# A change to a kernel

A Trainium2 kernel in Tile. Each change is traced through the code before it is run; then its result is given, and at the end why.

## The inputs

From the reference program:

~~~python
D_MODEL = 1024
BATCH = 1
SEQ = 512
DEPTH = 1
CHUNK = 64
MIX_A_WIDTH = D_MODEL // 2
MIX_B_WIDTH = D_MODEL - MIX_A_WIDTH
A_GROUPS = 8
A_GROUP_DIM = MIX_A_WIDTH // A_GROUPS
A_BLOCK = 128
B_HEADS = 8
B_HEAD_DIM = MIX_B_WIDTH // B_HEADS
B_LEFT_CHUNKS = 8
B_BAND = (B_LEFT_CHUNKS + 1) * CHUNK
REL_CLIP = 128
PEER_HEADS = 8
PEER_NKEYS = 128
PEER_EXPERTS = PEER_NKEYS * PEER_NKEYS
PEER_QDIM = 256
PEER_HALF = PEER_QDIM // 2
PEER_TOPK = 16
PEER_TOKEN_BLOCK = 128
IN_COLS = 2 * MIX_A_WIDTH + 3 * MIX_B_WIDTH
EPS = 1e-6
NEG_INF = -1e30
kernel_name = "hybrid_gmlp_chunkattn_peer_block"
_drawn_inputs = setup_inputs
def setup_inputs(seed: int = 0) -> dict:
    key = jax.random.key(seed)
    ks = jax.random.split(key, 16)
    f32 = jnp.float32
    nrm = lambda k, shape, sc: jax.random.normal(k, shape, f32) * sc
    return {
        "x": nrm(ks[0], (BATCH, SEQ, D_MODEL), 1.0),
        "ln_mix_g": 1.0 + nrm(ks[1], (DEPTH, D_MODEL), 0.02),
        "w_in": nrm(ks[2], (DEPTH, D_MODEL, IN_COLS), D_MODEL ** -0.5),
        "gmlp_norm_g": 1.0 + nrm(ks[3], (DEPTH, MIX_A_WIDTH), 0.02),
        "gmlp_w_s": nrm(ks[4], (DEPTH, A_GROUPS, A_BLOCK, A_BLOCK), A_BLOCK ** -0.5),
        "gmlp_b_s": 1.0 + nrm(ks[5], (DEPTH, A_GROUPS, A_BLOCK), 0.1),
        "q_norm_g": 1.0 + nrm(ks[6], (DEPTH, B_HEAD_DIM), 0.02),
        "k_norm_g": 1.0 + nrm(ks[7], (DEPTH, B_HEAD_DIM), 0.02),
        "rel_bias": nrm(ks[8], (DEPTH, B_HEADS, 2 * REL_CLIP + 1), 0.1),
        "w_out": nrm(ks[9], (DEPTH, D_MODEL, D_MODEL), D_MODEL ** -0.5),
        "ln_ffn_g": 1.0 + nrm(ks[10], (DEPTH, D_MODEL), 0.02),
        "peer_w_query": nrm(ks[11], (DEPTH, D_MODEL, PEER_HEADS * PEER_QDIM), D_MODEL ** -0.5),
        "peer_sub_keys": nrm(ks[12], (DEPTH, PEER_HEADS, 2, PEER_NKEYS, PEER_HALF), PEER_HALF ** -0.5),
        "peer_u": nrm(ks[13], (DEPTH, PEER_EXPERTS, D_MODEL), D_MODEL ** -0.5),
        "peer_v": nrm(ks[14], (DEPTH, PEER_EXPERTS, D_MODEL), 0.1),
    }
def setup_inputs(seed=0):
    import zlib
    import numpy as np
    out = dict(_drawn_inputs(seed))
    spreads = {}
    factors = {'ln_mix_g': 3.742,
     'gmlp_norm_g': 23.152,
     'q_norm_g': 8.0,
     'k_norm_g': 8.0,
     'rel_bias': 23.138,
     'ln_ffn_g': 64.0,
     'gmlp_b_s': 3.573}
    for name, (base, spread) in spreads.items():
        noise = np.random.default_rng([zlib.crc32(name.encode()), seed]).standard_normal(out[name].shape)
        drawn = base * np.exp(spread * noise) if base else spread * noise
        out[name] = __import__('jax').numpy.asarray(drawn.astype(out[name].dtype))
    for name, factor in factors.items():
        out[name] = (out[name] * factor).astype(out[name].dtype)
    return out
~~~

## The kernel

This version passes the check below.

~~~python
import itertools
from contextlib import ExitStack
import concourse.bass as bass
import concourse.tile as tile
from concourse import mybir
from concourse.masks import make_identity
F32 = mybir.dt.float32
F32R = mybir.dt.float32r
BF16 = mybir.dt.bfloat16
I32 = mybir.dt.int32
U32 = mybir.dt.uint32
AF = mybir.ActivationFunctionType
ALU = mybir.AluOpType
AX = mybir.AxisListType
PSUM = bass.MemoryType.PSUM
DRAM = bass.MemoryType.DRAM
P = 128
D = 1024
S = 512
TT = S // P
KT = D // P
WA = 512
HB = 8
NH = 8
TOPK = 16
NK = 128
CH = 256
EPS = 1e-6
LOW = -3.0e38
NPAIR = [TOPK // (i + 1) for i in range(TOPK)]
NCAND = sum(NPAIR)
POFF = [sum(NPAIR[:i]) for i in range(TOPK)]
GT = 1
ND = TT - GT
T0 = GT * P
NDT = ND * P
NB = 128
BC = 2
NCHK = NB // BC
RAW, HI, LO, ROW = 3, 5, 5, 4
AHEAD = 20
FILL = 1
SLACK = 4
PRIO = 400
GB = 4
TC = 8
TG = 32
NG = NDT // TG
BH = 32
def bcast_rows(ap, n):
    return bass.AP(tensor=ap.tensor, offset=ap.offset, ap=[[0, P], [1, n]])
def hybrid_block(tc, x, ln1, w_in, gng, wsT, bsb, qkg, bias, w_out, ln2c, ln2, wq, skT, uT, ud, vd, out, dbg=None):
    nc = tc.nc
    dbg = dbg or {}
    ctx = ExitStack()
    with ctx:
        const = ctx.enter_context(tc.tile_pool(name="const", bufs=1))
        wst = ctx.enter_context(tc.tile_pool(name="wst", bufs=2))
        ps_u = ctx.enter_context(tc.tile_pool(name="ps_u", bufs=2, space=PSUM))
        ps_a = ctx.enter_context(tc.tile_pool(name="ps_a", bufs=6, space=PSUM))
        dram = ctx.enter_context(tc.tile_pool(name="dram", bufs=1, space=DRAM))
        def pu():
            return ps_u.tile([P, 512], F32, name="pu", tag="pu")
        def pa():
            return ps_a.tile([P, 512], F32, name="pa", tag="pa")
        def big(tag, dt, bufs):
            return wst.tile([P, 1024], dt, name=tag, tag=tag, bufs=bufs)
        ident = const.tile([P, P], F32, name="ident")
        make_identity(nc, ident)
        iota_k = const.tile([P, P], F32, name="iota_k")
        nc.gpsimd.iota(iota_k, pattern=[[1, P]], base=0, channel_multiplier=0,
                       allow_small_or_imprecise_dtypes=True)
        def load_split(src, **dims):
            raw = big("raw", F32, RAW)
            hi = big("hi", F32R, HI)
            lo = big("lo", F32R, LO)
            fold = (lambda v: v.rearrange("p (a b) -> p a b", **dims)) if dims else (lambda v: v)
            nc.sync.dma_start(fold(raw), src)
            nc.scalar.activation(hi, raw, AF.Copy)
            nc.vector.tensor_tensor(lo, raw, hi.bitcast(F32), op=ALU.subtract)
            return fold(hi), fold(lo)
        def chunk_of(w, c):
            n = 1024 // CH
            parts = [load_split(w[j * n * P:(j + 1) * n * P, c * CH:(c + 1) * CH]
                                .rearrange("(k p) n -> p k n", p=P), b=CH) for j in range(KT // n)]
            def at(k, cols=slice(0, CH)):
                return tuple(v[:, k % n, cols] for v in parts[k // n])
            return at
        def mm3(ps, lh, rh, first, last):
            nc.tensor.matmul(ps, lh[0], rh[0], start=first, stop=False)
            nc.tensor.matmul(ps, lh[0], rh[1], start=False, stop=False)
            nc.tensor.matmul(ps, lh[1], rh[0], start=False, stop=last)
        def rms_scale(pool, ss, n, w):
            r = pool.tile([P, w], F32, name="rstd", tag=f"rstd{w}", bufs=2)
            nc.vector.tensor_scalar(r, ss, 1.0 / n, EPS, op0=ALU.mult, op1=ALU.add)
            nc.scalar.activation(r, r, AF.Sqrt)
            nc.vector.reciprocal(r, r)
            return r
        def norm_transposed(pool, tiles, gcol, hi, lo, junk_pool):
            xs = []
            for t in range(TT):
                ss = junk_pool.tile([P, 1], F32, name="ss", tag="ss", bufs=4)
                junk = junk_pool.tile([P, D], BF16, name="junk", tag="junk", bufs=2)
                nc.scalar.activation(junk, tiles[t], AF.Square, accum_out=ss)
                r = rms_scale(junk_pool, ss, D, 1)
                xt = junk_pool.tile([P, D], F32, name="xs", tag="xs", bufs=4)
                nc.vector.tensor_scalar(xt, tiles[t], r, None, op0=ALU.mult)
                xs.append(xt)
            for k in range(KT):
                ps = pa()
                for t in range(TT):
                    nc.tensor.transpose(ps[:, t * P:(t + 1) * P], xs[t][:, k * P:(k + 1) * P], ident)
                nc.scalar.activation(hi[:, k, :], ps, AF.Copy, scale=gcol[:, k:k + 1])
                nc.vector.scalar_tensor_tensor(lo[:, k, :], ps, gcol[:, k:k + 1], hi[:, k, :].bitcast(F32),
                                               op0=ALU.mult, op1=ALU.subtract)
            return xs
        x_r = x.rearrange("(t p) d -> t p d", p=P)
        out_r = out.rearrange("(t p) d -> t p d", p=P)
        g1c = const.tile([P, KT], F32, name="g1c")
        nc.sync.dma_start(g1c, ln1)
        g2c = const.tile([P, KT], F32, name="g2c")
        nc.sync.dma_start(g2c, ln2c)
        qkgt = const.tile([P, 2], F32, name="qkgt")
        nc.sync.dma_start(qkgt, qkg)
        xm_ctx = ExitStack()
        xm = xm_ctx.enter_context(tc.tile_pool(name="xm", bufs=1))
        xh = xm.tile([P, KT, S], F32R, name="xh")
        xl = xm.tile([P, KT, S], F32R, name="xl")
        mh = xm.tile([P, KT, S], F32R, name="mh")
        ml = xm.tile([P, KT, S], F32R, name="ml")
        pre_ctx = ExitStack()
        pre = pre_ctx.enter_context(tc.tile_pool(name="pre", bufs=1))
        qkT = pre.tile([P, 8, S], F32, name="qkT")
        v_sb = [pre.tile([P, WA], F32, name=f"v_sb{t}") for t in range(TT)]
        vn = [pre.tile([P, WA], F32, name=f"vn{t}") for t in range(TT)]
        ugT = pre.tile([P, 4, S], F32, name="ugT")
        def token_major(col, evac):
            w = chunk_of(w_in, col // CH)
            for t in range(TT):
                ps = pu()
                tok = slice(t * P, (t + 1) * P)
                for k in range(KT):
                    mm3(ps[:, :CH], (xh[:, k, tok], xl[:, k, tok]), w(k), k == 0, k == KT - 1)
                evac(t, ps[:, :CH])
        with tc.tile_pool(name="prea", bufs=1) as prea:
            x_t = []
            for t in range(TT):
                xt = prea.tile([P, D], F32, name="x_t", tag="xq", bufs=4)
                nc.sync.dma_start(xt, x_r[t])
                x_t.append(xt)
            norm_transposed(prea, x_t, g1c, xh, xl, prea)
            qk = [prea.tile([P, D], F32, name="qk", tag="xq", bufs=4) for t in range(TT)]
            for c in range(4):
                token_major(2 * WA + c * CH,
                            lambda t, ps: nc.scalar.copy(qk[t][:, c * CH:(c + 1) * CH], ps))
            for t in range(TT):
                sq = prea.tile([P, D], F32, name="sq", tag="xs", bufs=4)
                nc.scalar.activation(sq, qk[t], AF.Square)
                ss = prea.tile([P, 16], F32, name="ssh", tag="ssh", bufs=2)
                nc.vector.reduce_sum(ss, sq.rearrange("p (h d) -> p h d", d=64), axis=AX.X)
                r = rms_scale(prea, ss, 64, 16)
                qn = prea.tile([P, D], F32, name="qn", tag="xs", bufs=4)
                nc.vector.tensor_tensor(qn.rearrange("p (h d) -> p h d", d=64),
                                        qk[t].rearrange("p (h d) -> p h d", d=64),
                                        r[:, :, None].to_broadcast([P, 16, 64]), op=ALU.mult)
                for half in range(2):
                    ps = pa()
                    for j in range(4):
                        nc.tensor.transpose(ps[:, j * P:(j + 1) * P],
                                            qn[:, (4 * half + j) * P:(4 * half + j + 1) * P], ident)
                    nc.scalar.activation(qkT[:, 4 * half:4 * half + 4, t * P:(t + 1) * P],
                                         ps.rearrange("p (j t) -> p j t", t=P), AF.Copy,
                                         scale=qkgt[:, half:half + 1])
            for c in range(2):
                token_major(4 * WA + c * CH,
                            lambda t, ps: nc.scalar.copy(v_sb[t][:, c * CH:(c + 1) * CH], ps))
        with tc.tile_pool(name="preb", bufs=1) as preb:
            wst_t = preb.tile([P, 8, P], F32, name="wst_t")
            nc.sync.dma_start(wst_t, wsT)
            nc.gpsimd.memset(wst_t[64:128, :, 0:64], 0.0)
            bst = preb.tile([P, 4, P], F32, name="bst")
            nc.sync.dma_start(bst, bsb)
            gngt = preb.tile([P, WA], F32, name="gngt")
            nc.gpsimd.dma_start(gngt, bcast_rows(gng, WA))
            def rows_of(h):
                return slice((h % 2) * 64, (h % 2) * 64 + 64)
            bts, pes, pTs, pvs = {}, {}, {}, {}
            def scores(h, t):
                if t == 0:
                    bt = preb.tile([P, S], F32, name="bt", tag="bt", bufs=2)
                    nc.sync.dma_start(bt, bias[h])
                    nc.gpsimd.memset(bt[0:64, 448:512], -1.0e30)
                    bts[h] = bt
                rows = rows_of(h)
                nk = (t + 1) * P
                ps = pa()
                nc.tensor.matmul(ps[:, :nk], qkT[rows, h // 2, t * P:(t + 1) * P],
                                 qkT[rows, 4 + h // 2, :nk], start=True, stop=True)
                sc = preb.tile([P, S], F32, name="sc", tag="sc", bufs=2)
                nc.vector.scalar_tensor_tensor(sc[:, :nk], ps[:, :nk], 0.125, bts[h][:, S - nk:],
                                               op0=ALU.mult, op1=ALU.add)
                st = preb.tile([P, 4], F32, name="st", tag="st", bufs=4)
                nc.vector.tensor_reduce(st[:, 0:1], sc[:, :nk], axis=AX.X, op=ALU.max, negate=True)
                pe = preb.tile([P, S], F32, name="pe", tag="pe", bufs=3)
                nc.scalar.activation(pe[:, :nk], sc[:, :nk], AF.Exp, bias=st[:, 0:1], accum_out=st[:, 1:2])
                nc.vector.reciprocal(st[:, 2:3], st[:, 1:2])
                nc.vector.tensor_scalar(pe[:, :nk], pe[:, :nk], st[:, 2:3], None, op0=ALU.mult)
                pes[h, t] = pe
            def transposed(h, t):
                pe = pes.pop((h, t))
                nk = (t + 1) * P
                pt = pa()
                for j in range(t + 1):
                    nc.tensor.transpose(pt[:, j * P:(j + 1) * P], pe[:, j * P:(j + 1) * P], ident)
                pT = preb.tile([P, S], F32, name="pT", tag="pT", bufs=2)
                nc.scalar.copy(pT[:, :nk], pt[:, :nk])
                pTs[h, t] = pT
            def values(h, t):
                if h % 2 == 0 and t == 0:
                    pvs[h // 2] = pa()
                pv = pvs[h // 2]
                pT = pTs.pop((h, t))
                for j in range(t + 1):
                    nc.tensor.matmul(pv[rows_of(h), t * P:(t + 1) * P], v_sb[j][:, h * 64:(h + 1) * 64],
                                     pT[:, j * P:(j + 1) * P], start=j == 0, stop=j == t)
                if h % 2 == 1 and t == TT - 1:
                    k = 4 + h // 2
                    nc.scalar.activation(mh[:, k, :], pv, AF.Copy)
                    nc.vector.tensor_tensor(ml[:, k, :], pv, mh[:, k, :].bitcast(F32), op=ALU.subtract)
            def gate_values():
                for c in range(2):
                    w = chunk_of(w_in, (WA + c * CH) // CH)
                    for t in range(TT):
                        ps = pu()
                        tok = slice(t * P, (t + 1) * P)
                        for k in range(KT):
                            mm3(ps[:, :CH], (xh[:, k, tok], xl[:, k, tok]), w(k), k == 0, k == KT - 1)
                        nc.scalar.activation(vn[t][:, c * CH:(c + 1) * CH], ps[:, :CH], AF.Gelu_apprx_tanh)
                        yield
                for t in range(TT):
                    ss = preb.tile([P, 1], F32, name="ss", tag="ss", bufs=4)
                    junk = preb.tile([P, WA], BF16, name="junk", tag="junk", bufs=2)
                    nc.scalar.activation(junk, vn[t], AF.Square, accum_out=ss)
                    r = rms_scale(preb, ss, WA, 1)
                    nc.vector.scalar_tensor_tensor(vn[t], vn[t], r, gngt, op0=ALU.mult, op1=ALU.mult)
            def gated():
                for c in range(2):
                    w = chunk_of(w_in, c)
                    for m in range(2):
                        ps = pu()
                        for k in range(KT):
                            mm3(ps, w(k, slice(m * P, (m + 1) * P)), (xh[:, k, :], xl[:, k, :]),
                                k == 0, k == KT - 1)
                            if k % 4 == 3:
                                yield
                        nc.scalar.activation(ugT[:, 2 * c + m, :], ps, AF.Gelu_apprx_tanh)
            def spatial():
                for t in range(TT):
                    ps = pa()
                    for g in range(8):
                        nc.tensor.matmul(ps[(g % 2) * 64:(g % 2) * 64 + 64, (g // 2) * P:(g // 2 + 1) * P],
                                         vn[t][:, g * 64:(g + 1) * 64], wst_t[:, g, :], start=True, stop=True)
                    a = preb.tile([P, 4, P], F32, name="a", tag="a", bufs=2)
                    nc.vector.tensor_tensor(a, ps.rearrange("p (g i) -> p g i", i=P), bst, op=ALU.add)
                    tok = slice(t * P, (t + 1) * P)
                    nc.vector.tensor_tensor(a, a, ugT[:, :, tok], op=ALU.mult)
                    nc.scalar.activation(mh[:, 0:4, tok], a, AF.Copy)
                    nc.vector.tensor_tensor(ml[:, 0:4, tok], a, mh[:, 0:4, tok].bitcast(F32), op=ALU.subtract)
                    yield
            for _ in itertools.chain(gate_values(), gated()):
                pass
            fill = spatial()
            steps = [(h, t) for h in range(HB) for t in range(TT)]
            for i in range(len(steps) + 3):
                if i < len(steps):
                    scores(*steps[i])
                if 0 <= i - 2 < len(steps):
                    transposed(*steps[i - 2])
                next(fill, None)
                if 0 <= i - 3 < len(steps):
                    values(*steps[i - 3])
            for _ in fill:
                pass
        pre_ctx.close()
        xbp = ctx.enter_context(tc.tile_pool(name="xbp", bufs=1, side="right"))
        xbh = xbp.tile([P, KT, S], F32R, name="xbh")
        xbl = xbp.tile([P, KT, S], F32R, name="xbl")
        x2d = dram.tile([TT, P, D], F32, name="x2d")
        xbd = dram.tile([P, D], F32, name="xbd")
        with tc.tile_pool(name="prec", bufs=1) as preb:
            x2 = []
            for t in range(TT):
                xt = preb.tile([P, D], F32, name="x2", tag="x2", bufs=TT)
                nc.sync.dma_start(xt, x_r[t])
                x2.append(xt)
            for c in range(D // CH):
                w = chunk_of(w_out, c)
                for t in range(TT):
                    ps = pu()
                    tok = slice(t * P, (t + 1) * P)
                    for k in range(KT):
                        mm3(ps[:, :CH], (mh[:, k, tok], ml[:, k, tok]), w(k), k == 0, k == KT - 1)
                    cs = slice(c * CH, (c + 1) * CH)
                    nc.vector.tensor_tensor(x2[t][:, cs], x2[t][:, cs], ps[:, :CH], op=ALU.add)
            for t in range(TT):
                nc.sync.dma_start(x2d[t], x2[t])
            g2row = preb.tile([P, D], F32, name="g2row")
            nc.gpsimd.dma_start(g2row, bcast_rows(ln2, D))
            xs = norm_transposed(preb, x2, g2c, xbh, xbl, preb)
            nc.vector.tensor_tensor(xs[0], xs[0], g2row, op=ALU.mult)
            nc.sync.dma_start(xbd, xs[0])
        xm_ctx.close()
        rt = ctx.enter_context(tc.tile_pool(name="rt", bufs=1))
        eidx = rt.tile([P, TT, NH * TOPK], F32, name="eidx")
        gate = rt.tile([P, TT, NH * TOPK], F32, name="gate")
        eint = rt.tile([P, NH * TOPK], I32, name="eint")
        hw = rt.tile([P, NH * TOPK], F32, name="hw")
        actp = ctx.enter_context(tc.tile_pool(name="actp", bufs=1, side="right"))
        acts = {}
        def first_product(c):
            act = actp.tile([P, BC, NDT], F32, name="act", tag="act", bufs=AHEAD + 1)
            for b in range(BC):
                hi, lo = load_split(uT[c * BC + b], b=P)
                ps = pu()
                for k in range(KT):
                    mm3(ps[:, :NDT], (hi[:, k, :], lo[:, k, :]),
                        (xbh[:, k, T0:], xbl[:, k, T0:]), k == 0, k == KT - 1)
                nc.scalar.activation(act[:, b, :], ps[:, :NDT], AF.Gelu_apprx_tanh)
            acts[c] = act
        routing = ExitStack()
        rq = routing.enter_context(tc.tile_pool(name="rq", bufs=1))
        bits = rq.tile([P, 6], U32, name="bits")
        for i in range(6):
            nc.vector.memset(bits[:, i:i + 1], 1 << i)
        def top16(val, pos, src, scratch):
            nc.vector.max(val[:, 0:8], src)
            nc.vector.max_index(pos[:, 0:8], val[:, 0:8], src)
            nc.vector.match_replace(scratch, val[:, 0:8], src, LOW)
            nc.vector.max(val[:, 8:16], scratch)
            nc.vector.max_index(pos[:, 8:16], val[:, 8:16], scratch)
        for h in range(NH):
            w = chunk_of(wq, h)
            skt = rq.tile([P, 2, NK], F32, name="skt", tag="skt", bufs=2)
            nc.sync.dma_start(skt, skT[:, 2 * h:2 * h + 2, :])
            top = rq.tile([P, 2, TT, 2, TOPK], F32, name="top", tag="top", bufs=2)
            pos = rq.tile([P, TT, 2, TOPK], U32, name="pos", tag="pos", bufs=2)
            for p2 in range(2):
                ps = pa()
                for k in range(KT):
                    mm3(ps, w(k, slice(p2 * P, (p2 + 1) * P)), (xbh[:, k, :], xbl[:, k, :]),
                        k == 0, k == KT - 1)
                qt = rq.tile([P, S], F32, name="qt", tag="qt", bufs=2)
                nc.scalar.copy(qt, ps)
                sp = pa()
                for t in range(TT):
                    nc.tensor.matmul(sp[:, t * P:(t + 1) * P], qt[:, t * P:(t + 1) * P],
                                     skt[:, p2, :], start=True, stop=True)
                sc = rq.tile([P, TT, NK], F32, name="scr", tag="scr", bufs=2)
                nc.scalar.copy(sc, sp.rearrange("p (t n) -> p t n", n=NK))
                for t in range(TT):
                    rep = rq.tile([P, NK], F32, name="rep", tag="rep", bufs=2)
                    top16(top[:, 0, t, p2, :], pos[:, t, p2, :], sc[:, t, :], rep)
            nc.vector.tensor_scalar(top[:, 1, :, 0, :], pos[:, :, 0, :], float(NK), None, op0=ALU.mult)
            nc.vector.tensor_copy(top[:, 1, :, 1, :], pos[:, :, 1, :])
            cand = rq.tile([P, 2, TT, NCAND], F32, name="cand", tag="cand", bufs=2)
            a = top.rearrange("p a t q r -> p (a t) q r")
            c = cand.rearrange("p a t n -> p (a t) n")
            for i in range(8):
                n = NPAIR[i]
                nc.vector.tensor_tensor(c[:, :, POFF[i]:POFF[i] + n], a[:, :, 1, 0:n],
                                        a[:, :, 0, i:i + 1].to_broadcast([P, 2 * TT, n]), op=ALU.add)
            nc.vector.tensor_tensor(c[:, :, POFF[8]:NCAND], a[:, :, 0, 8:16],
                                    a[:, :, 1, 0:1].to_broadcast([P, 2 * TT, 8]), op=ALU.add)
            best = rq.tile([P, TT, TOPK], F32, name="best", tag="best", bufs=2)
            bpos = rq.tile([P, TT, TOPK], U32, name="bpos", tag="bpos", bufs=2)
            for t in range(TT):
                rep = rq.tile([P, NCAND], F32, name="rep2", tag="rep2", bufs=2)
                top16(best[:, t, :], bpos[:, t, :], cand[:, 0, t, :], rep)
            mask = rq.tile([P, 6, TT * TOPK], U32, name="mask", tag="mask", bufs=1)
            nc.vector.tensor_tensor(mask, bpos.rearrange("p t k -> p (t k)")[:, None, :]
                                    .to_broadcast([P, 6, TT * TOPK]),
                                    bits[:, :, None].to_broadcast([P, 6, TT * TOPK]), op=ALU.bitwise_and)
            mask = mask.rearrange("p l (t k) -> p l t k", k=TOPK)
            tree = rq.tile([P, TT, TOPK, 32], F32, name="tree", tag="tree", bufs=1)
            nc.scalar.copy(tree, cand[:, 1, :, None, 0:32].to_broadcast([P, TT, TOPK, 32]))
            for i in reversed(range(6)):
                if i == 5:
                    n = NCAND - 32
                    other = cand[:, 1, :, None, 32:NCAND].to_broadcast([P, TT, TOPK, n])
                else:
                    n = 1 << i
                    other = tree[:, :, :, n:2 * n]
                nc.vector.copy_predicated(tree[:, :, :, 0:n],
                                          mask[:, i, :, :, None].to_broadcast([P, TT, TOPK, n]), other)
            hs = slice(h * TOPK, (h + 1) * TOPK)
            nc.vector.tensor_copy(eidx[:, :, hs], tree[:, :, :, 0])
            ex = rq.tile([P, TT, TOPK], F32, name="ex", tag="ex", bufs=2)
            nc.vector.tensor_tensor(ex, best, best[:, :, 0:1].to_broadcast([P, TT, TOPK]), op=ALU.subtract)
            nc.scalar.activation(ex, ex, AF.Exp)
            zs = rq.tile([P, TT], F32, name="zs", tag="zs", bufs=2)
            nc.vector.reduce_sum(zs, ex, axis=AX.X)
            nc.vector.reciprocal(zs, zs)
            nc.vector.tensor_tensor(gate[:, :, hs], ex, zs[:, :, None].to_broadcast([P, TT, TOPK]),
                                    op=ALU.mult)
            for _ in range(FILL):
                first_product(len(acts))
        nc.vector.tensor_copy(eint, eidx[:, 0, :])
        routing.close()
        if "eidx" in dbg:
            nc.sync.dma_start(dbg["eidx"], eidx)
            nc.sync.dma_start(dbg["gate"], gate)
        gd = dram.tile([NB // GB, P, NG, GB * TG], F32, name="gd")
        gp_ctx = ExitStack()
        gp = gp_ctx.enter_context(tc.tile_pool(name="gp", bufs=1))
        def gates_of(t):
            ei = gp.tile([P, NH * TOPK], I32, name="ei", tag="ei", bufs=1)
            ii = gp.tile([P, 2, NH * TOPK], I32, name="ii", tag="ii", bufs=1)
            ff = gp.tile([P, 2, NH * TOPK], F32, name="ff", tag="ff", bufs=1)
            nc.vector.tensor_copy(ei, eidx[:, t, :])
            nc.vector.tensor_scalar(ii[:, 0, :], ei, 7, None, op0=ALU.logical_shift_right)
            nc.vector.tensor_scalar(ii[:, 1, :], ei, NK - 1, None, op0=ALU.bitwise_and)
            nc.vector.tensor_copy(ff, ii)
            ps = pa()
            nc.tensor.transpose(ps[:, 0:P], ff[:, 0, :], ident)
            nc.tensor.transpose(ps[:, P:2 * P], ff[:, 1, :], ident)
            nc.tensor.transpose(ps[:, 2 * P:3 * P], gate[:, t, :], ident)
            it = ps[:, 0:2 * P].rearrange("p (a t) -> p a t", a=2)
            gt = gp.tile([P, P], F32, name="gt", tag="gt", bufs=2)
            nc.scalar.copy(gt, ps[:, 2 * P:3 * P])
            return it, gt
        def gate_chunk(t, c, g, sts):
            it, gt = g
            ts_ = slice(c * TC, (c + 1) * TC)
            full = [P, TC, P]
            am = gp.tile([P, TC, P], F32, name="am", tag="am", bufs=2)
            bm = gp.tile([P, TC, P], F32, name="bm", tag="bm", bufs=2)
            io = iota_k[:, None, :].to_broadcast(full)
            nc.vector.tensor_tensor(bm, io, it[:, 1, ts_, None].to_broadcast(full), op=ALU.is_equal)
            nc.gpsimd.tensor_tensor(bm, bm, gt[:, ts_, None].to_broadcast(full), op=ALU.mult)
            nc.vector.tensor_tensor(am, io, it[:, 0, ts_, None].to_broadcast(full), op=ALU.is_equal)
            for q in range(TC // 4):
                ps = pa()
                for i in range(4):
                    nc.tensor.matmul(ps[:, i * P:(i + 1) * P], am[:, 4 * q + i, :], bm[:, 4 * q + i, :],
                                     start=True, stop=True)
                pv = ps.rearrange("p (t b) -> p b t", b=NB)
                t0 = (c * TC + 4 * q) % TG
                for x, st in enumerate(sts):
                    nc.scalar.copy(st[:, :, t0:t0 + 4], pv[:, x * BH:(x + 1) * BH, :])
        done = 0
        for t in range(GT, TT):
            g = gates_of(t)
            for n in range(P // TG):
                sts = [gp.tile([P, BH, TG], F32, name="gst", tag="gst", bufs=5) for _ in range(NB // BH)]
                for c in range(TG // TC):
                    gate_chunk(t, n * (TG // TC) + c, g, sts)
                    done += 1
                    while len(acts) < min(AHEAD, NH * FILL + (AHEAD - NH * FILL) * done // (ND * P // TC)):
                        first_product(len(acts))
                for x, st in enumerate(sts):
                    qs = slice(x * BH // GB, (x + 1) * BH // GB)
                    nc.sync.dma_start(gd[qs, :, (t - GT) * (P // TG) + n, :].rearrange("q p f -> p q f"),
                                      st.rearrange("p (q b) t -> p q (b t)", b=GB))
        gp_ctx.close()
        ep = ctx.enter_context(tc.tile_pool(name="ep", bufs=1))
        xb0 = ep.tile([P, D], F32, name="xb0")
        nc.sync.dma_start(xb0, xbd)
        acc0 = ep.tile([P, D], F32, name="acc0")
        nc.sync.dma_start(acc0, x2d[0])
        def gather_u(j):
            row = ep.tile([P, D], F32, name="row", tag="row", bufs=ROW)
            nc.gpsimd.indirect_dma_start(out=row, out_offset=None, in_=ud,
                                         in_offset=bass.IndirectOffsetOnAxis(ap=eint[:, j:j + 1], axis=0))
            nc.vector.scalar_tensor_tensor(row, row, 1.0, xb0, op0=ALU.mult, op1=ALU.mult,
                                           accum_out=hw[:, j:j + 1])
            if j % TOPK == TOPK - 1:
                hs = slice(j + 1 - TOPK, j + 1)
                nc.scalar.activation(hw[:, hs], hw[:, hs], AF.Gelu_apprx_tanh)
                nc.vector.tensor_tensor(hw[:, hs], hw[:, hs], gate[:, 0, hs], op=ALU.mult)
        def gather_v(j):
            row = ep.tile([P, D], F32, name="row", tag="row", bufs=ROW)
            nc.gpsimd.indirect_dma_start(out=row, out_offset=None, in_=vd,
                                         in_offset=bass.IndirectOffsetOnAxis(ap=eint[:, j:j + 1], axis=0))
            nc.vector.scalar_tensor_tensor(acc0, row, hw[:, j:j + 1], acc0, op0=ALU.mult, op1=ALU.add)
        gathers = []
        for h in range(NH + 1):
            for j in range(TOPK):
                if h < NH:
                    gathers.append((gather_u, h * TOPK + j))
                if h > 0:
                    gathers.append((gather_v, (h - 1) * TOPK + j))
        def gather_some(n):
            for _ in range(min(n, len(gathers))):
                f, j = gathers.pop(0)
                f(j)
        accs = [[pa() for _ in range(2)] for _ in range(ND)]
        gcs = {}
        def second_product(c):
            if (c * BC) % GB == 0:
                gc = ep.tile([P, NG, GB, TG], F32, name="gc", tag="gc", bufs=2)
                nc.sync.dma_start(gc.rearrange("p n b t -> p (n b t)"),
                                  gd[c * BC // GB].rearrange("p n f -> p (n f)"))
                gcs[0] = gc
            gc = gcs[0]
            w = [load_split(vd.rearrange("(a b) d -> a b d", b=NB)[:, c * BC + b, :]) for b in range(BC)]
            act = acts.pop(c)
            wh = ep.tile([P, BC, NDT], F32R, name="wh", tag="wh", bufs=2)
            wl = ep.tile([P, BC, NDT], F32R, name="wl", tag="wl", bufs=2)
            for b in range(BC):
                bb = (c * BC + b) % GB
                av = act[:, b, :].rearrange("p (n t) -> p n t", t=TG)
                nc.vector.tensor_tensor(av, av, gc[:, :, bb, :], op=ALU.mult)
            nc.scalar.activation(wh, act, AF.Copy)
            mark = nc.vector.tensor_tensor(wl, act, wh.bitcast(F32), op=ALU.subtract)
            for b in range(BC):
                first = c == 0 and b == 0
                last = c == NCHK - 1 and b == BC - 1
                for t in range(ND):
                    tok = slice(t * P, (t + 1) * P)
                    for half in range(2):
                        ds_ = slice(half * 512, (half + 1) * 512)
                        nc.tensor.matmul(accs[t][half], wh[:, b, tok], w[b][0][:, ds_], start=first, stop=False)
                        nc.tensor.matmul(accs[t][half], wh[:, b, tok], w[b][1][:, ds_], start=False, stop=False)
                    for half in range(2):
                        ds_ = slice(half * 512, (half + 1) * 512)
                        nc.tensor.matmul(accs[t][half], wl[:, b, tok], w[b][0][:, ds_], start=False, stop=last)
            return mark
        total = len(gathers)
        weight = 2 * NCHK - AHEAD
        with tc.manual_schedule(engines={mybir.EngineType.PE}):
            for c in range(NCHK):
                with tc.high_priority(offset=PRIO):
                    mark = second_product(c)
                    if c + AHEAD < NCHK:
                        first_product(c + AHEAD)
                passed = c + 1 + min(c + 1, NCHK - AHEAD)
                with tc.issue_after(mark.ins if hasattr(mark, "ins") else mark):
                    gather_some(min(total, total * passed // (weight - SLACK)) - (total - len(gathers)))
            gather_some(len(gathers))
        nc.sync.dma_start(out_r[0], acc0)
        for t in range(ND):
            res = ep.tile([P, D], F32, name="res", tag="row", bufs=ROW)
            nc.sync.dma_start(res, x2d[GT + t])
            for half in range(2):
                ds_ = slice(half * 512, (half + 1) * 512)
                nc.vector.tensor_tensor(res[:, ds_], res[:, ds_], accs[t][half], op=ALU.add)
            nc.sync.dma_start(out_r[GT + t], res)
def layouts(inputs):
    import numpy as np
    f = {k: np.asarray(v) for k, v in inputs.items()}
    diff = np.arange(P)[:, None] + 384 - np.arange(S)[None, :]
    rel = np.clip(diff, -128, 128) + 128
    a = {
        "x": f["x"][0],
        "ln1": f["ln_mix_g"][0].reshape(KT, P).T,
        "w_in": f["w_in"][0],
        "gng": f["gmlp_norm_g"][0],
        "wsT": f["gmlp_w_s"][0].transpose(2, 0, 1),
        "bsb": np.broadcast_to(f["gmlp_b_s"][0].reshape(4, 2, 1, P), (4, 2, 64, P)).transpose(1, 2, 0, 3)
        .reshape(P, 4, P),
        "qkg": np.stack([np.tile(f["q_norm_g"][0], 2), np.tile(f["k_norm_g"][0], 2)], axis=1),
        "bias": f["rel_bias"][0][:, rel],
        "w_out": f["w_out"][0],
        "ln2c": f["ln_ffn_g"][0].reshape(KT, P).T,
        "ln2": f["ln_ffn_g"][0],
        "wq": f["peer_w_query"][0],
        "skT": f["peer_sub_keys"][0].transpose(3, 0, 1, 2).reshape(P, 2 * NH, NK),
        "uT": f["peer_u"][0].reshape(P, NB, KT, P).transpose(1, 3, 2, 0).reshape(NB, P, KT * P),
        "ud": f["peer_u"][0],
        "vd": f["peer_v"][0],
    }
    return {k: np.ascontiguousarray(v) for k, v in a.items()}
def kernel(**inputs):
    import concourse.bacc as bacc
    from concourse.bass_utils import run_bass_kernel_spmd
    nc = bacc.Bacc("TRN2", target_bir_lowering=False, num_devices=1)
    arrays, args = {}, []
    for name, a in layouts(inputs).items():
        arrays[f"in_{name}"] = a
        args.append(nc.dram_tensor(f"in_{name}", a.shape, mybir.dt.from_np(a.dtype), kind="ExternalInput").ap())
    args.append(nc.dram_tensor("out_0", (S, D), F32, kind="ExternalOutput").ap())
    with tile.TileContext(nc) as tc:
        hybrid_block(tc, *args)
    r = run_bass_kernel_spmd(nc, [arrays], core_ids=[0])
    return r.results[0]["out_0"].reshape(1, S, D)
~~~

## The check

Each version is built for the chip and then run in the instruction-level simulator with its race detector on. The run must end, and the outputs must be finite and agree with the reference within bounds. A version can fail by a data race, a semaphore race, a deadlock, NaN or inf, wrong values, a read of memory that it has not written, or a refusal by the build. The simulator fills memory that was never written with NaN and refuses most reads of bytes that still belong to an earlier tile. Tile gives a tile its slot at its first write; tiles of one tag take their slots in the order in which the code first writes them, while other ready work may be reordered; a deadlock over slots is found when the kernel is built. The race detector takes semaphore waits and drains, with what follows from them, as order. Queue order serves between TensorE's matmuls and transposes, except in the row-tile case below; on another engine it does not order a compute instruction's write after an earlier compute instruction's read, whatever the distance. It also counts as data races, when nothing orders them, two engines on one PSUM bank and 32-partition quadrant, reads included; two matmuls from different row tiles of one tiling mode into one bank and quadrant; and two Pool instructions in which different Q7 cores both read or both write the same 16 partitions, the cores being counted from each operand's start partition. A wait on an engine's compute instruction covers its earlier compute instructions. Most reads of SBUF or PSUM bytes last written under another tensor's name are refused, padding included.

## Change 1, to the kernel above

~~~diff
--- before.py
+++ after.py
@@ -37,8 +37,10 @@
 NB = 128
 BC = 2
 NCHK = NB // BC
+LAG = 3
 RAW, HI, LO, ROW = 3, 5, 5, 4
 AHEAD = 20
+LAST = 1
 FILL = 1
 SLACK = 4
 PRIO = 400
@@ -49,7 +51,7 @@
 BH = 32
 def bcast_rows(ap, n):
     return bass.AP(tensor=ap.tensor, offset=ap.offset, ap=[[0, P], [1, n]])
-def hybrid_block(tc, x, ln1, w_in, gng, wsT, bsb, qkg, bias, w_out, ln2c, ln2, wq, skT, uT, ud, vd, out, dbg=None):
+def hybrid_block(tc, x, ln1, w_in, gng, wsT, bsb, qkg, bias, w_out, ln2, wq, skT, uT, ud, vd, out, dbg=None):
     nc = tc.nc
     dbg = dbg or {}
     ctx = ExitStack()
@@ -96,30 +98,28 @@
             nc.scalar.activation(r, r, AF.Sqrt)
             nc.vector.reciprocal(r, r)
             return r
-        def norm_transposed(pool, tiles, gcol, hi, lo, junk_pool):
+        def norm_transposed(pool, tiles, gain, hi, lo):
             xs = []
             for t in range(TT):
-                ss = junk_pool.tile([P, 1], F32, name="ss", tag="ss", bufs=4)
-                junk = junk_pool.tile([P, D], BF16, name="junk", tag="junk", bufs=2)
+                ss = pool.tile([P, 1], F32, name="ss", tag="ss", bufs=4)
+                junk = pool.tile([P, D], BF16, name="junk", tag="junk", bufs=2)
                 nc.scalar.activation(junk, tiles[t], AF.Square, accum_out=ss)
-                r = rms_scale(junk_pool, ss, D, 1)
-                xt = junk_pool.tile([P, D], F32, name="xs", tag="xs", bufs=4)
-                nc.vector.tensor_scalar(xt, tiles[t], r, None, op0=ALU.mult)
+                r = rms_scale(pool, ss, D, 1)
+                xt = pool.tile([P, D], F32, name="xs", tag="xs", bufs=4)
+                nc.vector.scalar_tensor_tensor(xt, tiles[t], r, gain, op0=ALU.mult, op1=ALU.mult)
                 xs.append(xt)
-            for k in range(KT):
-                ps = pa()
-                for t in range(TT):
-                    nc.tensor.transpose(ps[:, t * P:(t + 1) * P], xs[t][:, k * P:(k + 1) * P], ident)
-                nc.scalar.activation(hi[:, k, :], ps, AF.Copy, scale=gcol[:, k:k + 1])
-                nc.vector.scalar_tensor_tensor(lo[:, k, :], ps, gcol[:, k:k + 1], hi[:, k, :].bitcast(F32),
-                                               op0=ALU.mult, op1=ALU.subtract)
+                for j in range(2):
+                    ps = pa()
+                    for k in range(4):
+                        nc.tensor.transpose(ps[:, k * P:(k + 1) * P], xt[:, (4 * j + k) * P:(4 * j + k + 1) * P],
+                                            ident)
+                    to = (slice(None), slice(4 * j, 4 * j + 4), slice(t * P, (t + 1) * P))
+                    pv = ps.rearrange("p (k t) -> p k t", t=P)
+                    nc.scalar.copy(hi[to], pv)
+                    nc.vector.tensor_tensor(lo[to], pv, hi[to].bitcast(F32), op=ALU.subtract)
             return xs
         x_r = x.rearrange("(t p) d -> t p d", p=P)
         out_r = out.rearrange("(t p) d -> t p d", p=P)
-        g1c = const.tile([P, KT], F32, name="g1c")
-        nc.sync.dma_start(g1c, ln1)
-        g2c = const.tile([P, KT], F32, name="g2c")
-        nc.sync.dma_start(g2c, ln2c)
         qkgt = const.tile([P, 2], F32, name="qkgt")
         nc.sync.dma_start(qkgt, qkg)
         xm_ctx = ExitStack()
@@ -148,7 +148,9 @@
                 xt = prea.tile([P, D], F32, name="x_t", tag="xq", bufs=4)
                 nc.sync.dma_start(xt, x_r[t])
                 x_t.append(xt)
-            norm_transposed(prea, x_t, g1c, xh, xl, prea)
+            g1 = prea.tile([P, D], F32, name="g1")
+            nc.gpsimd.dma_start(g1, bcast_rows(ln1, D))
+            norm_transposed(prea, x_t, g1, xh, xl)
             qk = [prea.tile([P, D], F32, name="qk", tag="xq", bufs=4) for t in range(TT)]
             for c in range(4):
                 token_major(2 * WA + c * CH,
@@ -199,9 +201,9 @@
                 sc = preb.tile([P, S], F32, name="sc", tag="sc", bufs=2)
                 nc.vector.scalar_tensor_tensor(sc[:, :nk], ps[:, :nk], 0.125, bts[h][:, S - nk:],
                                                op0=ALU.mult, op1=ALU.add)
-                st = preb.tile([P, 4], F32, name="st", tag="st", bufs=4)
+                st = preb.tile([P, 4], F32, name="st", tag="st", bufs=6)
                 nc.vector.tensor_reduce(st[:, 0:1], sc[:, :nk], axis=AX.X, op=ALU.max, negate=True)
-                pe = preb.tile([P, S], F32, name="pe", tag="pe", bufs=3)
+                pe = preb.tile([P, S], F32, name="pe", tag="pe", bufs=LAG + 1)
                 nc.scalar.activation(pe[:, :nk], sc[:, :nk], AF.Exp, bias=st[:, 0:1], accum_out=st[:, 1:2])
                 nc.vector.reciprocal(st[:, 2:3], st[:, 1:2])
                 nc.vector.tensor_scalar(pe[:, :nk], pe[:, :nk], st[:, 2:3], None, op0=ALU.mult)
@@ -212,7 +214,7 @@
                 pt = pa()
                 for j in range(t + 1):
                     nc.tensor.transpose(pt[:, j * P:(j + 1) * P], pe[:, j * P:(j + 1) * P], ident)
-                pT = preb.tile([P, S], F32, name="pT", tag="pT", bufs=2)
+                pT = preb.tile([P, S], F32, name="pT", tag="pT", bufs=3)
                 nc.scalar.copy(pT[:, :nk], pt[:, :nk])
                 pTs[h, t] = pT
             def values(h, t):
@@ -271,14 +273,14 @@
                 pass
             fill = spatial()
             steps = [(h, t) for h in range(HB) for t in range(TT)]
-            for i in range(len(steps) + 3):
+            for i in range(len(steps) + LAG + 2):
                 if i < len(steps):
                     scores(*steps[i])
-                if 0 <= i - 2 < len(steps):
-                    transposed(*steps[i - 2])
+                if 0 <= i - LAG < len(steps):
+                    transposed(*steps[i - LAG])
                 next(fill, None)
-                if 0 <= i - 3 < len(steps):
-                    values(*steps[i - 3])
+                if 0 <= i - LAG - 2 < len(steps):
+                    values(*steps[i - LAG - 2])
             for _ in fill:
                 pass
         pre_ctx.close()
@@ -288,6 +290,8 @@
         x2d = dram.tile([TT, P, D], F32, name="x2d")
         xbd = dram.tile([P, D], F32, name="xbd")
         with tc.tile_pool(name="prec", bufs=1) as preb:
+            g2row = preb.tile([P, D], F32, name="g2row")
+            nc.gpsimd.dma_start(g2row, bcast_rows(ln2, D))
             x2 = []
             for t in range(TT):
                 xt = preb.tile([P, D], F32, name="x2", tag="x2", bufs=TT)
@@ -304,10 +308,7 @@
                     nc.vector.tensor_tensor(x2[t][:, cs], x2[t][:, cs], ps[:, :CH], op=ALU.add)
             for t in range(TT):
                 nc.sync.dma_start(x2d[t], x2[t])
-            g2row = preb.tile([P, D], F32, name="g2row")
-            nc.gpsimd.dma_start(g2row, bcast_rows(ln2, D))
-            xs = norm_transposed(preb, x2, g2c, xbh, xbl, preb)
-            nc.vector.tensor_tensor(xs[0], xs[0], g2row, op=ALU.mult)
+            xs = norm_transposed(preb, x2, g2row, xbh, xbl)
             nc.sync.dma_start(xbd, xs[0])
         xm_ctx.close()
         rt = ctx.enter_context(tc.tile_pool(name="rt", bufs=1))
@@ -318,7 +319,11 @@
         actp = ctx.enter_context(tc.tile_pool(name="actp", bufs=1, side="right"))
         acts = {}
         def first_product(c):
+            for _ in first_products(c):
+                pass
+        def first_products(c):
             act = actp.tile([P, BC, NDT], F32, name="act", tag="act", bufs=AHEAD + 1)
+            acts[c] = act
             for b in range(BC):
                 hi, lo = load_split(uT[c * BC + b], b=P)
                 ps = pu()
@@ -326,7 +331,7 @@
                     mm3(ps[:, :NDT], (hi[:, k, :], lo[:, k, :]),
                         (xbh[:, k, T0:], xbl[:, k, T0:]), k == 0, k == KT - 1)
                 nc.scalar.activation(act[:, b, :], ps[:, :NDT], AF.Gelu_apprx_tanh)
-            acts[c] = act
+                yield
         routing = ExitStack()
         rq = routing.enter_context(tc.tile_pool(name="rq", bufs=1))
         bits = rq.tile([P, 6], U32, name="bits")
@@ -344,6 +349,7 @@
             nc.sync.dma_start(skt, skT[:, 2 * h:2 * h + 2, :])
             top = rq.tile([P, 2, TT, 2, TOPK], F32, name="top", tag="top", bufs=2)
             pos = rq.tile([P, TT, 2, TOPK], U32, name="pos", tag="pos", bufs=2)
+            qts = []
             for p2 in range(2):
                 ps = pa()
                 for k in range(KT):
@@ -351,15 +357,21 @@
                         k == 0, k == KT - 1)
                 qt = rq.tile([P, S], F32, name="qt", tag="qt", bufs=2)
                 nc.scalar.copy(qt, ps)
+                qts.append(qt)
+            fill = itertools.chain(*[first_products(len(acts) + i) for i in range(FILL)])
+            for p2 in range(2):
                 sp = pa()
                 for t in range(TT):
-                    nc.tensor.matmul(sp[:, t * P:(t + 1) * P], qt[:, t * P:(t + 1) * P],
+                    nc.tensor.matmul(sp[:, t * P:(t + 1) * P], qts[p2][:, t * P:(t + 1) * P],
                                      skt[:, p2, :], start=True, stop=True)
                 sc = rq.tile([P, TT, NK], F32, name="scr", tag="scr", bufs=2)
                 nc.scalar.copy(sc, sp.rearrange("p (t n) -> p t n", n=NK))
+                next(fill, None)
                 for t in range(TT):
                     rep = rq.tile([P, NK], F32, name="rep", tag="rep", bufs=2)
                     top16(top[:, 0, t, p2, :], pos[:, t, p2, :], sc[:, t, :], rep)
+            for _ in fill:
+                pass
             nc.vector.tensor_scalar(top[:, 1, :, 0, :], pos[:, :, 0, :], float(NK), None, op0=ALU.mult)
             nc.vector.tensor_copy(top[:, 1, :, 1, :], pos[:, :, 1, :])
             cand = rq.tile([P, 2, TT, NCAND], F32, name="cand", tag="cand", bufs=2)
@@ -402,8 +414,6 @@
             nc.vector.reciprocal(zs, zs)
             nc.vector.tensor_tensor(gate[:, :, hs], ex, zs[:, :, None].to_broadcast([P, TT, TOPK]),
                                     op=ALU.mult)
-            for _ in range(FILL):
-                first_product(len(acts))
         nc.vector.tensor_copy(eint, eidx[:, 0, :])
         routing.close()
         if "eidx" in dbg:
@@ -432,12 +442,13 @@
             it, gt = g
             ts_ = slice(c * TC, (c + 1) * TC)
             full = [P, TC, P]
-            am = gp.tile([P, TC, P], F32, name="am", tag="am", bufs=2)
-            bm = gp.tile([P, TC, P], F32, name="bm", tag="bm", bufs=2)
+            am = gp.tile([P, TC, P], F32, name="am", tag="am", bufs=3)
+            bm = gp.tile([P, TC, P], F32, name="bm", tag="bm", bufs=3)
             io = iota_k[:, None, :].to_broadcast(full)
             nc.vector.tensor_tensor(bm, io, it[:, 1, ts_, None].to_broadcast(full), op=ALU.is_equal)
             nc.gpsimd.tensor_tensor(bm, bm, gt[:, ts_, None].to_broadcast(full), op=ALU.mult)
             nc.vector.tensor_tensor(am, io, it[:, 0, ts_, None].to_broadcast(full), op=ALU.is_equal)
+            yield
             for q in range(TC // 4):
                 ps = pa()
                 for i in range(4):
@@ -447,20 +458,34 @@
                 t0 = (c * TC + 4 * q) % TG
                 for x, st in enumerate(sts):
                     nc.scalar.copy(st[:, :, t0:t0 + 4], pv[:, x * BH:(x + 1) * BH, :])
-        done = 0
-        for t in range(GT, TT):
-            g = gates_of(t)
-            for n in range(P // TG):
-                sts = [gp.tile([P, BH, TG], F32, name="gst", tag="gst", bufs=5) for _ in range(NB // BH)]
-                for c in range(TG // TC):
-                    gate_chunk(t, n * (TG // TC) + c, g, sts)
-                    done += 1
-                    while len(acts) < min(AHEAD, NH * FILL + (AHEAD - NH * FILL) * done // (ND * P // TC)):
-                        first_product(len(acts))
-                for x, st in enumerate(sts):
-                    qs = slice(x * BH // GB, (x + 1) * BH // GB)
-                    nc.sync.dma_start(gd[qs, :, (t - GT) * (P // TG) + n, :].rearrange("q p f -> p q f"),
-                                      st.rearrange("p (q b) t -> p q (b t)", b=GB))
+        def gate_chunks():
+            for t in range(GT, TT):
+                g = gates_of(t)
+                for n in range(P // TG):
+                    sts = [gp.tile([P, BH, TG], F32, name="gst", tag="gst", bufs=6) for _ in range(NB // BH)]
+                    for c in range(TG // TC):
+                        yield gate_chunk(t, n * (TG // TC) + c, g, sts)
+                    yield store(t, n, sts)
+        def store(t, n, sts):
+            yield
+            for x, st in enumerate(sts):
+                qs = slice(x * BH // GB, (x + 1) * BH // GB)
+                nc.sync.dma_start(gd[qs, :, (t - GT) * (P // TG) + n, :].rearrange("q p f -> p q f"),
+                                  st.rearrange("p (q b) t -> p q (b t)", b=GB))
+        done, before = 0, []
+        for g in gate_chunks():
+            next(g, None)
+            before.append(g)
+            if len(before) > 1:
+                for _ in before.pop(0):
+                    pass
+            done += 1
+            while len(acts) < min(AHEAD - LAST, NH * FILL + (AHEAD - NH * FILL) * done // (NG * (TG // TC + 1))):
+                first_product(len(acts))
+        for _ in before.pop(0):
+            pass
+        while len(acts) < AHEAD:
+            first_product(len(acts))
         gp_ctx.close()
         ep = ctx.enter_context(tc.tile_pool(name="ep", bufs=1))
         xb0 = ep.tile([P, D], F32, name="xb0")
@@ -552,7 +577,7 @@
     rel = np.clip(diff, -128, 128) + 128
     a = {
         "x": f["x"][0],
-        "ln1": f["ln_mix_g"][0].reshape(KT, P).T,
+        "ln1": f["ln_mix_g"][0],
         "w_in": f["w_in"][0],
         "gng": f["gmlp_norm_g"][0],
         "wsT": f["gmlp_w_s"][0].transpose(2, 0, 1),
@@ -561,7 +586,6 @@
         "qkg": np.stack([np.tile(f["q_norm_g"][0], 2), np.tile(f["k_norm_g"][0], 2)], axis=1),
         "bias": f["rel_bias"][0][:, rel],
         "w_out": f["w_out"][0],
-        "ln2c": f["ln_ffn_g"][0].reshape(KT, P).T,
         "ln2": f["ln_ffn_g"][0],
         "wq": f["peer_w_query"][0],
         "skT": f["peer_sub_keys"][0].transpose(3, 0, 1, 2).reshape(P, 2 * NH, NK),
~~~

### Trace

1. Hunks in order.
 - Constants `LAG = 3` and `LAST = 1`; `ln2c` leaves the signature.
 - `norm_transposed` takes a `gain` row, folds it in before the transposes, and loops per token tile over two `pa` banks of four transposes.
 - `g1c` and `g2c` go; `g1` (pool `prea`, 4 KiB) arrives by DMA.
 - Attention: `st` has 6 slots, `pe` 4, `pT` 3; the lags become 3 and 5.
 - `g2row` is loaded at the head of `prec`; the later product on `xs[0]` is gone.
 - `first_products` is a generator that sets `acts[c]` at its start.
 - Routing: both `qt` come first, then both score sets, with the fill between.
 - Gates: `am` and `bm` have 3 slots, `gst` 6; chunk bodies are split by `yield`, and stores become generators.
 - `layouts`: `ln1` is flat, `ln2c` is removed.

2. Arguments. The dictionary order is now x, ln1, w_in, gng, wsT, bsb, qkg, bias, w_out, ln2, wq, skT, uT, ud, vd, then `out_0`. The signature reads the same sixteen names. `bcast_rows(ln1, D)` builds [[0,128],[1,1024]] over a flat 1024-element tensor, so it stays in bounds.

3. Normalisation values. Old: `hi` = round(ps·g[feature]), with the gain as a per-partition scale after the transpose. New: `xt` = tiles·r·gain along the free axis. For j=0, t=0, block k puts features k·128..k·128+127 at ps columns k·128.., and `to` = (all, 0:4, 0:128). For j=1, t=3, features 512.. go to `hi[:, 4:8, 384:512]`. Feature block 4j+k lands at index 4j+k, as readers `xh[:, k, tok]` expect. The eight (j,t) pairs write every byte of both tiles.
 Is the gain applied twice to `xs[0]`? The separate product by `g2row` was deleted, so `xbd` holds one gain. The difference from the old arithmetic is at most one fp32 rounding.

4. Legality there. `nc.vector.scalar_tensor_tensor(xt, tiles[t], r, gain, ...)` has two SBUF tensors and an SBUF scalar, all starting at partition 0. The quadrant hang in the Trainium skill's VectorE page needs different start quadrants, so it does not arise. `tensor_tensor(lo[to], pv, hi[to].bitcast(F32))` has one PSUM input, within that limit. `nc.scalar.copy(hi[to], pv)` reads fp32 PSUM and writes an F32R SBUF tile, so the result is rounded on write as by the activation Copy it replaces. Four transposes fill 512 fp32, one bank. Does a later transpose damage an earlier one's data in that bank? The Trainium skill's PSUM page says the clear takes bits and not data, and nothing accumulates here. ScalarE and VectorE both read the bank, but `lo` reads `hi[to]` and therefore follows the copy.

5. Liveness of `xs`. Four slots, four tiles in `prec`; `xs[0]` lives until `dma_start(xbd, xs[0])`, and no fifth tile of that tag is written there. In `prea`, `sq` and `qn` follow the transposes that release them. `g1` and `g2row` are DMA-written before the first `scalar_tensor_tensor`, under their own names.

6. Attention loop. Range 32+3+2 = 37.
 - i=0: scores 0.
 - i=3: scores 3, transposed 0.
 - i=5: scores 5, transposed 2, values 0.
 - i=36: values 31.
 `pe`: scores i writes while i-1, i-2, i-3 live; that is 4 of 4, and pe of i-4 was consumed at step i-1. `pT`: at step i, transposed i-3 writes while i-4 and i-5 live; 3 of 3, and i-6 was consumed at step i-1. `st` is read only inside `scores`. `bt` of head h is read only by `scores`, which runs head by head, so two slots do.
 `pv` spans the eight steps of a head pair and holds one of six `pa` slots; `ps`, `pt` and the spatial bank are each read out in their own step. No slot waits on an instruction written after it.
 Row tiles: scores with h odd uses rows 64..127. Could it reuse a bank last written by another row tile with only queue order between? The slot is released after its VectorE or ScalarE reader, and that reader waited for the earlier matmul, so a semaphore lies between.

7. Routing. `chunk_of(wq, h)` holds two `hi` and two `lo` slots; both p2 passes read them before `fill` starts, and each `first_products` step takes one more of each, 3 of 5. `qt` has two slots and `qts` two tiles; head h+1's first `qt` waits for head h's score matmuls, already issued. `skt` and `scr` keep their use.
 `first_products(len(acts) + i)` evaluates its number when the list is built: h=0 gives c=0, h=7 gives c=7. The first `next(fill, None)` does b=0, the second b=1, and the drain loop ends the generator. `acts` is then h+1 long. The later `c = cand.rearrange(...)` cannot reach the generator, whose `c` is its own parameter.

8. Gate generators, first trips. `gates_of(1)`; chunk 0 head; `before` has one entry. Chunk 1 head, then chunk 0's tail. Chunk 3 head, chunk 2's tail. Store stops at its bare `yield`, then chunk 3's tail. Next n: chunk 0 head, then the store's DMAs; chunk 1 head, then chunk 0's tail. So the DMAs of one n precede the first write of the next n's `gst` tiles and follow every write of their own. Of 6 slots 4 are old and 2 free; the third new tile waits for an already issued store. No cycle.
 Are arguments late-bound? `gate_chunk(...)` and `store(t, n, sts)` receive values at the call, so they are fixed.
 `am`/`bm`: two chunks live, three slots. `it` is read only in heads; by the time `gates_of(2)` runs all sixteen heads of t=1 and the last tail are issued. Its bank is one of six; tails take two at a time and read them out. `gt` has two slots.
 The final `before.pop(0)` finds the last store and runs it.

9. Counts. Yields: 12·(4+1) = 60, equal to `NG * (TG // TC + 1)`. At done=60 the bound is min(19, 8+12) = 19; the closing `while` makes 20. `second_product` pops 0..63, and `first_product(c + AHEAD)` supplies 20..63. With 20 live and one being made, 21 `act` slots suffice.

10. Space in the gate phase, bytes per partition: const 512+512+32 = 1056; wst 12288+20480+20480 = 53248; xbp 32768; rt 5120; actp 21·3072 = 64512; gp 512+1024+1024+1024+12288+12288+24576 = 52736. Total 209440. The Trainium skill's SBUF page gives about 208 KiB usable; about 3,400 bytes remain. In `prea`: 1056+53248+65536+40960+about 41400 = about 202200, also inside.

11. Pool: the `bm` product is unchanged apart from rotation over a third slot; VectorE's rewrite of a slot waits for the matmuls that read it. Tile supplies these semaphores, and the change opens no critical section.

12. Weighing. No fault was found. The riskiest new access is the first write of the next `gst` group one chunk ahead of the pipeline; `before.pop(0)`, running the store before that tail, closes it. The tight space sum is second, with about 3,400 bytes left. The forecast is that the build succeeds and the values agree.

Verdict before the run: it passes the check (chance of passing: 89 in 100).

### Result

The version passed the check.

## Why change 1 passed

A near version read memory that it had not written, or went out of bounds:

~~~text
RuntimeError: Attempt to read data for sbuf tensor gst_4710 (id: 647) accessed memory that's potentially conflicting with
  - pos_4200 (line 351, 
~~~

From that version to this one:

~~~diff
--- before.py
+++ after.py
@@ -468,9 +468,9 @@
                     yield store(t, n, sts)
         def store(t, n, sts):
+            yield
             for x, st in enumerate(sts):
                 qs = slice(x * BH // GB, (x + 1) * BH // GB)
                 nc.sync.dma_start(gd[qs, :, (t - GT) * (P // TG) + n, :].rearrange("q p f -> p q f"),
                                   st.rearrange("p (q b) t -> p q (b t)", b=GB))
-            yield
         done, before = 0, []
         for g in gate_chunks():
~~~

The easiest place to break is the store of a finished `gst` group, because a chunk's copies into `sts` now run only in its tail, after the `yield` in `gate_chunk`. The driver calls `next(g, None)` on each new generator before `before.pop(0)` is drained.

When `store` arrives, the fourth chunk of the group (c = 3 when n = 0) has built `am` and `bm` but copied nothing. Its `t0` values are 24 and 28, so columns 24 to 31 of all four `gst` tiles are unwritten. The bare `yield` at the head of `store` stops it there; the pop then runs that tail, and the DMAs go out one turn later, after the next group's first head, or after the loop for the last group.

The near version has that `yield` after the DMAs. Its `next(g, None)` issues them before the tail, so they read 8 of 32 columns per block that `gst` never wrote. The message says so: the read of `gst_4710` touches bytes still belonging to `pos_4200`, a tile of the closed routing pool. That the missing columns are the bytes it hit is likely; the message is cut short.

The deciding rule comes from the checker and the message: most reads of SBUF or PSUM bytes last written under another tensor's name are refused, the store's read of `gst` among them. Tile orders a read only after writes already traced.

The trace in hindsight. The forecast was right. Step 8 decided it: it ran the generators by hand, had "Store stops at its bare `yield`, then chunk 3's tail", and concluded that the DMAs "follow every write of their own". Step 12 then ranked the next group's first write as riskiest, while the near run shows the read of the current group's last columns is what that `yield` guards; step 8 had closed that too.

Recounted: 60 yields, 20 chunks in `acts`, 21 `act` slots, 37 attention steps, 209440 bytes with about 3,400 left. The pass settles the space doubt of step 10 for the build. It settles nothing about a chip, which was not run.

To carry over. When a loop body is split into generators that a driver advances one ahead, list the order in which heads, tails and stores are issued, and check that a store's first `next` does not read what the previous chunk's tail has yet to write.
